# A change to a kernel

A Trainium2 kernel in Tile for eight cores. Each change is traced through the code before it is run; then its result is given, and at the end why.

## The inputs

From the reference program:

~~~python
D_MODEL = 1024
BATCH = 1
SEQ = 128
DEPTH = 2
DEC_BATCH = 1
DEC_SEQ = 1024
PAST_LEN = 256
GRID_W = 64
N_MIXERS = 2
N_HYENA = (DEPTH + 1) // 2
N_MLA = DEPTH // 2
EPS = 1e-6
HY_WIDTH = D_MODEL
SHORT_CONV = 3
FILTER_BANDS = 16
FILTER_EMB = 1 + 2 * FILTER_BANDS
FILTER_HIDDEN = 64
FAST_DECAY_PCT = 0.3
SLOW_DECAY_PCT = 1.5
DECAY_TARGET = 1e-2
N_HEADS = 16
Q_LORA = 384
KV_LORA = 256
QK_NOPE = 64
QK_ROPE = 32
V_HEAD = 64
ROPE_THETA = 10000.0
Q_BLOCK = 128
MLA_IN = Q_LORA + KV_LORA + QK_ROPE + N_HEADS * V_HEAD
kernel_name = 'hybrid_hyena_mla_diffusion_step'
_drawn_inputs = setup_float32
def setup_float32(seed: int = 0) -> dict:
    key = jax.random.key(0)
    ks = iter(jax.random.split(key, 40))
    f32 = jnp.float32
    def nrm(shape, s=1.0):
        return jax.random.normal(next(ks), shape, f32) * s
    D = D_MODEL
    return {
        'x_prompt': nrm((BATCH, SEQ, D)),
        'x_sample': nrm((DEC_BATCH, DEC_SEQ, D)),
        'cache_ckv': nrm((DEC_BATCH, N_MLA, PAST_LEN, KV_LORA)),
        'cache_kpe': nrm((DEC_BATCH, N_MLA, PAST_LEN, QK_ROPE)),
        'c': nrm((DEC_BATCH, D)),
        'c_ctx': nrm((D,)),
        'norm_w': 1.0 + nrm((DEPTH, D), 0.02),
        'ada_w': nrm((DEPTH, D, 3 * D), 0.5 * D ** -0.5),
        'ada_b': nrm((DEPTH, 3 * D), 0.02),
        'hy_w_in': nrm((N_HYENA, D, 4 * HY_WIDTH), D ** -0.5),
        'hy_conv_w': nrm((N_HYENA, SHORT_CONV, 3 * HY_WIDTH), 0.5),
        'hy_conv_b': nrm((N_HYENA, 3 * HY_WIDTH), 0.02),
        'hy_f_w1': nrm((N_HYENA, FILTER_EMB, FILTER_HIDDEN), FILTER_EMB ** -0.5),
        'hy_f_b1': nrm((N_HYENA, FILTER_HIDDEN), 0.02),
        'hy_f_freq': 1.0 + nrm((N_HYENA, FILTER_HIDDEN), 0.1),
        'hy_f_w2': nrm((N_HYENA, FILTER_HIDDEN, FILTER_HIDDEN), FILTER_HIDDEN ** -0.5),
        'hy_f_b2': nrm((N_HYENA, FILTER_HIDDEN), 0.02),
        'hy_f_w3': nrm((N_HYENA, FILTER_HIDDEN, 2 * HY_WIDTH), FILTER_HIDDEN ** -0.5),
        'hy_f_bias': nrm((N_HYENA, HY_WIDTH), 0.1),
        'hy_w_out': nrm((N_HYENA, HY_WIDTH, D), HY_WIDTH ** -0.5),
        'mla_w_in': nrm((N_MLA, D, MLA_IN), D ** -0.5),
        'mla_q_norm': 1.0 + nrm((N_MLA, Q_LORA), 0.02),
        'mla_w_qb': nrm((N_MLA, Q_LORA, N_HEADS * (QK_NOPE + QK_ROPE)), Q_LORA ** -0.5),
        'mla_kv_norm': 1.0 + nrm((N_MLA, KV_LORA), 0.02),
        'mla_w_kvb': nrm((N_MLA, KV_LORA, N_HEADS * (QK_NOPE + V_HEAD)), KV_LORA ** -0.5),
        'mla_w_o': nrm((N_MLA, N_HEADS * V_HEAD, D), (N_HEADS * V_HEAD) ** -0.5),
        'final_norm': 1.0 + nrm((D,), 0.02),
    }
def setup_float32(seed=0):
    import zlib
    import numpy as np
    out = dict(_drawn_inputs(seed))
    spreads = {}
    factors = {'cache_ckv': 8.0,
     'cache_kpe': 8.0,
     'norm_w': 2.977,
     'hy_conv_b': 8.0,
     'hy_f_b1': 8.0,
     'hy_f_freq': 8.0,
     'hy_f_b2': 8.0,
     'hy_f_bias': 3.347,
     'mla_q_norm': 8.0,
     'mla_kv_norm': 7.321,
     'final_norm': 7.588}
    for name, (base, spread) in spreads.items():
        noise = np.random.default_rng([zlib.crc32(name.encode()), seed]).standard_normal(out[name].shape)
        drawn = base * np.exp(spread * noise) if base else spread * noise
        out[name] = __import__('jax').numpy.asarray(drawn.astype(out[name].dtype))
    for name, factor in factors.items():
        out[name] = (out[name] * factor).astype(out[name].dtype)
    return out
def setup_inputs():
    return {k: jnp.asarray(v).astype(jnp.bfloat16) for k, v in setup_float32(0).items()}
~~~

## The kernel

This version passes the check below. Parts that the changes do not touch are left out, as marked.

~~~python
import math
import ml_dtypes
import numpy as np
import concourse.bass as bass
from concourse import mybir
from concourse.kernels.custom_comms.operand import get_peer_info
from concourse.libnrt import PhysicalAddress, logical_to_physical_core_id
from concourse.kernels.custom_comms.mesh import tile_mesh_allgather_device, tile_mesh_alltoall_device
AF = mybir.ActivationFunctionType
ALU = mybir.AluOpType
AX = mybir.AxisListType
BF = mybir.dt.bfloat16
H = mybir.dt.float16
F32 = mybir.dt.float32
G8 = [list(range(8))]
# ... lines 16 to 26 left out
def _consts():
# ... lines 28 to 46 left out
    P = np.stack(
        [
            np.cos(angp(k)) / 16.0,
            np.sin(angp(ks)) / 16.0,
            (np.cos(angp(k)) * wp).T,
            (np.sin(angp(ks)) * wp).T,
# ... lines 53 to 62 left out
    P = np.concatenate([P, ex[None]])
# ... lines 64 to 78 left out
    mx = math.log(1e-2) / 0.3
    mn = math.log(1e-2) / 1.5
    d = np.abs(np.linspace(mn, mx, 1024, dtype=np.float32)).reshape(8, 128)
# ... lines 82 to 99 left out
def kernel(tc, ins, outs):
    nc = tc.nc
    V, S, T, P = nc.vector, nc.scalar, nc.tensor, nc.gpsimd
# ... lines 103 to 108 left out
    with tc.sbuf_pool(name="main", bufs=1) as sb:
        def tl(shape, dt, name):
            return sb.tile(shape, dt, name=name)
        s1cm = tc.sbuf_pool(name="ph1", bufs=1)
        s1 = s1cm.__enter__()
        adaw = [s1.tile([128, 8, 384], BF, name="adaw%d" % l) for l in range(2)]
        small = tl([38, 128], BF, "small")
        small2 = tl([17, 128], BF, "small2")
        IB = tl([128, 2, 128], BF, "IB")
        PT = tl([128, 9, 128], H, "PT")
        IH = tl([128, 128], H, "IH")
# ... lines 120 to 130 left out
        xoA = s1.tile([80, 1024], BF, name="xoA", tag="xoA")
        xoB = s1.tile([64, 1024], BF, name="xoB", tag="xoB")
        coT = tl([128, 144], F32, "coT")
        wqb = tl([128, 3, 192], BF, "wqb")
        wkv = tl([128, 2, 256], BF, "wkv")
# ... lines 136 to 142 stand in the diff
            nc.sync.dma_start(out=xoB[:], in_=ins["x_sample"][0][c64b, :])
            for t_ in range(2):
                nc.sync.dma_start(
                    out=coT[64 + 32 * t_ : 96 + 32 * t_], in_=C["CO"][bass.ds(pid, 1), :, t_, :].rearrange("a p t -> (a p) t")
                )
# ... lines 148 to 151 left out
        def tab(nm):
            t_ = s1.tile([128, 4, 4, 512], H, name=nm, tag="tab", bufs=2)
            nc.sync.dma_start(out=t_[:], in_=C[nm][:])
# ... lines 155 to 157 left out
        man.__enter__()
# ... lines 159 to 174 left out
        ident = IH[:]
        altc, sgn = PT[:, 8, 0:1], PT[0:1, 8, :]
        rows = {"c": 0, "ab": 16, "nw": 22, "qn": 38, "kn": 41, "cw0": 43, "cw1": 46, "cw2": 49, "cb": 52}
        vecs = tl([128, 55], F32, "vecs")
        vec = lambda key, j=0: vecs[:, rows[key] + j : rows[key] + j + 1]
        epsc = tl([128, 1], F32, "epsc")
        V.memset(epsc[:], EPS)
        mhalf = tl([128, 1], F32, "mhalf")
        V.memset(mhalf[:], -0.5)
        e0 = tl([1, 128], H, "e0")
        V.memset(e0[:], 0.0)
        V.memset(e0[0:1, 0:1], 16.0)
        x1T = tl([128, 8, 144], H, "x1T")
        mods = tl([128, 2, 2, 24], F32, "mods")
        A = tl([128, 2, 2, 8], F32, "A")
        rcv = tl([128, 8, 144], H, "rcv")
        snd = tl([128, 8, 144], H, "snd")
        xoT = tl([128, 8, 144], BF, "xoT")
        big = tl([128, 4, 8, 144], H, "big")
        with tc.psum_pool(name="ps1", bufs=8) as ps:
            def pb(shape, dt, name):
                return ps.tile(shape, dt, name=name, tag="b")
            pv = pb([128, 38], BF, "pv")
            T.transpose(pv[:], small[:], identb[0:38, 0:38])
            V.tensor_copy(out=vecs[:, 0:38], in_=pv[:])
            sc = tl([128, 8, 2], H, "sc")
            S.activation(
                sc[:].rearrange("p k c -> p c k"), vecs[:, 0:16].rearrange("p (c k) -> p c k", c=2), AF.Silu
            )
            def ada_mine(l):
                pa = pb([128, 3, 2], F32, "pa")
                for b in range(3):
                    for k in range(8):
                        T.matmul(
                            pa[:, b, :], lhsT=adaw[l][:, k, b * 128 : (b + 1) * 128], rhs=sc[:, k, :],
                            start=(k == 0), stop=(k == 7),
                        )
                am = tl([128, 3, 2], F32, "am%d" % l)
# ... lines 213 to 215 left out
            ag = [tl([128, 8, 6], F32, "ag%d" % l) for l in range(2)]
# ... lines 217 to 220 left out
            def ada_mods(l):
                agv = ag[l][:].rearrange("p r (b c) -> p r b c", b=3)
                for cnd in range(2):
# ... lines 224 to 226 left out
                    V.scalar_tensor_tensor(
                        out=A[:, l, cnd, :], in0=mods[:, l, cnd, 8:16], scalar=1.0,
                        in1=vecs[:, rows["nw"] + 8 * l : rows["nw"] + 8 * l + 8], op0=ALU.add, op1=ALU.mult,
                    )
            zc = [(0, 512), (512, 512), (1024, 128)]
            ss = tl([128, 9], F32, "ss")
            rr = tl([128, 9], F32, "rr")
            hT = s1.tile([128, 8, 1152], H, name="hT", tag="hT")
            fv = tl([64, 8], F32, "fv")
# ... lines 236 to 242 left out
            nrm = tl([128, 6], F32, "nrm")
            xh, pxs = {}, {}
            def sq(a):
                jk = s1.tile([128, 1024], BF, name="jk", bufs=1)
                S.activation(jk[:], xr(a), AF.Square, scale=1.0 / 32, accum_out=ss[:, a : a + 1])
                P.tensor_tensor(out=ss[:, a : a + 1], in0=ss[:, a : a + 1], in1=epsc[:], op=ALU.add)
                P.tensor_tensor(out=rr[:, a : a + 1], in0=ss[:, a : a + 1], in1=mhalf[:], op=ALU.pow)
            def nt(a):
                xh[a] = s1.tile([128, 1024], H, name="xh", bufs=2)
                V.tensor_scalar(xh[a][:], xr(a), rr[:, a : a + 1], None, op0=ALU.mult)
                pxs[a] = pb([128, 8, 128], H, "px")
                for k in range(8):
                    T.transpose(pxs[a][:, k, :], xh[a][:, k * 128 : (k + 1) * 128], ident)
# ... lines 256 to 267 left out
            def La(i, b):
                o, w = zc[i]
                S.activation(hd[:, o : o + w], pf[i][:, 0:w], AF.Identity, scale=fv[:, 3:4], bias=fv[:, b : b + 1])
# ... lines 271 to 274 left out
            def L1s(i):
                o, w = zc[i]
                S.activation(nn[:, o : o + w], hd[:, o : o + w], AF.Sin, scale=6.283185)
                S.activation(hq[:, 0, o : o + w], hd[:, o : o + w], AF.Sin, scale=6.283185)
# ... lines 279 to 281 left out
            def L2s(i):
                o, w = zc[i]
                S.activation(h2[:, o : o + w], hd[:, o : o + w], AF.Sin, scale=6.283185)
# ... lines 285 to 288 left out
            def hhv(h, i):
                o, w = zc[i]
                oo = o if o < 1024 else 1028
                V.tensor_tensor(out=hh[:, h, oo : oo + w], in0=pf["h", h, i][:, 0:w], in1=dec[:, o : o + w], op=ALU.mult)
            def habs(h):
                jk = s1.tile([128, 1024], BF, name="jk", bufs=1)
                S.activation(jk[:], hh[:, h, 0:1024], AF.Abs, accum_out=nrm[:, h : h + 1])
                jk = s1.tile([128, 1024], BF, name="jk", bufs=1)
                S.activation(jk[:, 0:128], hh[:, h, 1028:1156], AF.Abs, accum_out=nrm[:, 2 + h : 3 + h])
            def hfold(h):
                for j, op in enumerate((ALU.add, ALU.subtract)):
# ... lines 300 to 341 left out
            bias = tl([128, 4], F32, "bias")
# ... lines 343 to 366 left out
            def pev(b, i):
                o, w = zc[i]
                kw = dict(bias=bias[:, b : b + 1]) if o < 1024 else {}
# ... lines 370 to 417 left out
            V.tensor_scalar(nrm[:, 0:4], nrm[:, 0:4], 16.0, None, op0=ALU.mult)
            V.tensor_scalar(nrm[:, 4:6], nrm[:, 1:4:2], -1.0, None, op0=ALU.mult)
            dg = s1.tile([128, 6, 128], H, name="dg")
            for i in range(6):
                V.tensor_scalar(dg[:, i, :], ident, nrm[:, i : i + 1], None, op0=ALU.mult)
# ... lines 423 to 432 left out
            for i in range(4):
                p = pb([128, 4, 128], F32, "pf")
                for j in range(4):
                    cs_ = slice(j * 128, (j + 1) * 128)
# ... lines 437 to 459 left out
            def spectrum(gs):
                for g, src, par, ri, edge in gs:
                    p = pb([128, 4, 128], F32, "pf")
                    for i in range(4):
                        for kt in range(4):
                            T.matmul(
                                p[:, i, :], lhsT=TH[:, g, kt, i * 128 : (i + 1) * 128], rhs=ffT[:, src, kt, :],
                                start=(kt == 0), stop=(kt == 3 and edge is None),
                            )
                        if edge is not None:
# ... lines 470 to 474 left out
            for kt in range(4):
                T.matmul(p[:], lhsT=altc, rhs=ffT[:, 0, kt, :], start=(kt == 0), stop=False)
# ... lines 477 to 480 left out
            for i in range(2):
                p = pb([128, 4, 128], H, "pf")
                for j in range(4):
                    T.transpose(p[:, j, :], uv[:, i, j * 128 : (j + 1) * 128], ident)
# ... lines 485 to 487 left out
            T.transpose(p[:], z[:, 1026:1154], ident)
# ... lines 489 to 504 left out
            P.tensor_tensor(out=Yp[:, 2, :], in0=Zp[:, 0, :], in1=Hp[:, 0, :], op=ALU.mult)
            P.tensor_tensor(out=Yp[:, 3, :], in0=Zp[:, 1, :], in1=Hp[:, 1, :], op=ALU.mult)
            P.tensor_tensor(out=Yp[:, 0, :], in0=Yp[:, 2, :], in1=Yp[:, 3, :], op=ALU.subtract)
            P.tensor_tensor(out=Yp[:, 2, :], in0=Zp[:, 0, :], in1=Hp[:, 1, :], op=ALU.mult)
            P.tensor_tensor(out=Yp[:, 3, :], in0=Zp[:, 1, :], in1=Hp[:, 2, :], op=ALU.mult)
# ... lines 510 to 513 left out
            m1 = s1.tile([128, 2, 512], H, name="m1", tag="xh", bufs=2)
            m2 = s1.tile([128, 2, 512], H, name="m2", tag="xh", bufs=2)
            def forward(g, src, par, ri):
                p = pb([128, 4, 128], F32, "pf")
                for i in range(4):
                    for kt in range(4):
                        T.matmul(
                            p[:, i, :], lhsT=TF[:, g, kt, i * 128 : (i + 1) * 128], rhs=uvT[:, src, kt, :],
                            start=(kt == 0), stop=(kt == 3),
                        )
                S.copy(out=ZZ[:, par, ri, :], in_=p[:].rearrange("p i c -> p (i c)"))
            def product(par):
                for ci, m_ in ((0, m1), (1, m2)):
                    h_ = HH[:, par] if (ci == 0 or par == 1) else HB[:]
                    V.tensor_tensor(
                        out=m_[:], in0=h_.rearrange("p r i c -> p r (i c)"),
                        in1=ZZ[:, par, ci, :].unsqueeze(1).to_broadcast([128, 2, 512]), op=ALU.mult,
# ... lines 531 to 539 left out
            for src, n_, o in ((xoA, 80, 0), (xoB, 64, 80)):
                px = pb([128, 8, 80], BF, "px")
                for k in range(8):
                    T.transpose(px[:, k, 0:n_], src[:, k * 128 : (k + 1) * 128], identb[0:n_, 0:n_])
                pxs[o] = px
            V.tensor_tensor(
                out=snd[:, :, 0:16], in0=pyp[:].rearrange("p (r t) -> p r t", r=8),
                in1=sgt[:, 1026:1154].rearrange("p (r t) -> p r t", r=8), op=ALU.mult,
# ... lines 548 to 550 left out
            for j in range(2):
                for dst, (ri, g) in ((pQ, ((1, 1), (0, 2))[j]), (pP, ((0, 0), (1, 3))[j])):
                    for mt in range(4):
                        T.matmul(
                            dst[:], lhsT=YY[:, j, ri, mt, :], rhs=TI[:, g, mt, :],
# ... lines 556 to 560 left out
            for h in range(2):
                yo = yy[:, 0, :] if h == 0 else yy[:, 1, ::-1]
                V.tensor_tensor(out=yo, in0=pP[:], in1=Qs[:], op=(ALU.add, ALU.subtract)[h])
                V.tensor_tensor(
                    out=snd[:, :, 16 + 64 * h : 80 + 64 * h], in0=yy[:, h, :].rearrange("p (r t) -> p r t", r=8),
                    in1=sgt[:, 512 * h : 512 * h + 512].rearrange("p (r t) -> p r t", r=8), op=ALU.mult,
                )
            tile_mesh_alltoall_device(tc, rcv[:], snd[:], replica_groups=G8)
            for src, n_, o in ((xoA, 80, 0), (xoB, 64, 80)):
                V.tensor_copy(out=xoT[:, :, o : o + n_], in_=pxs[o][:, :, 0:n_])
            ada_mods(1)
            for i, (l, c0) in enumerate(((0, 16), (1, None), (1, 0), (1, 16))):
                for cnd, o, w in ((1, 0, 16), (0, 16, 128)):
                    src = A[:, 1, cnd, :] if c0 is None else mods[:, l, cnd, c0 : c0 + 8]
                    (S.copy if i in (2, 3) else V.tensor_copy)(
                        out=big[:, i, :, o : o + w], in_=src.unsqueeze(2).to_broadcast([128, 8, w])
                    )
        s1cm.__exit__(None, None, None)
        latecm = tc.sbuf_pool(name="late", bufs=1)
        late = latecm.__enter__()
# ... lines 581 to 587 stand in the diff
            V.tensor_copy(out=t_, in_=rcv[0:1, 0, 0:1])
        nc.sync.dma_start(out=csT[:], in_=C["CS"][:])
        nc.sync.dma_start(out=wmg[:], in_=ins["mla_w_in"][0][:, 672:1696].rearrange("(k p) n -> p k n", p=128))
        kvg = tl2([128, 8, 3, 144], H, "kvg")
        qg = tl2([128, 8, 3, 144], H, "qg")
        sg2 = tl2([128, 8, 144], H, "sg2")
        groups = ((0, 80), (80, 64))
        gb = tl2([80, 1024], H, "gb")
        gall = tl2([128, 1024], H, "gall")
        x1t = tl2([80, 1024], H, "x1t")
        K = tl2([128, 2, 1408], H, "K")
        Q = tl2([128, 2, 1152], H, "Q")
        VV = tl2([128, 11, 4, 64], H, "VV")
        cT = tl2([128, 2, 256], H, "cT")
        wkn = tl2([128, 2, 128], BF, "wkn")
        wqn = tl2([128, 3, 128], BF, "wqn")
        wqr = tl2([128, 2, 3, 96], BF, "wqr")
        wrk = tl2([128, 8, 64], BF, "wrk")
        kv4 = wmi[:, :, 640:672].rearrange("p k (g t e) -> p k g t e", g=2, t=2)
        wr4 = wrk[:, :, 32:64].rearrange("p k (g t e) -> p k g t e", g=2, t=2)
        P.tensor_copy(out=wrk[:, :, 0:32], in_=wmi[:, :, 640:672])
        for g in range(2):
            P.tensor_scalar(wr4[:, :, g, 0, :], kv4[:, :, g, 1, :], -1.0, None, op0=ALU.mult)
            P.tensor_copy(out=wr4[:, :, g, 1, :], in_=kv4[:, :, g, 0, :])
        f2 = lambda t_: t_[:].rearrange("p s t -> p (s t)")
        f3 = lambda t_: t_[:].rearrange("p r s t -> p r (s t)")
        cccm = tc.collective(replica_groups=G8, shared_outs=[f3(kvg), f3(qg)], sems=2)
        cc = cccm.__enter__()
# ... lines 616 to 623 stand in the diff
            in_=wkv[:].rearrange("p k (h c) -> p k h c", h=2)[:, :, :, 0:64],
        )
        wq4 = wqb[:].rearrange("p k (h c) -> p k h c", h=2)
        P.tensor_copy(out=wqn[:].rearrange("p k (h c) -> p k h c", h=2), in_=wq4[:, :, :, 0:64])
        for h in range(2):
            c0 = 64 - 64 * h
            P.tensor_copy(out=wqr[:, 0, :, c0 : c0 + 32], in_=wq4[:, :, h, 64:96])
            for g in range(2):
                P.tensor_scalar(
                    wqr[:, 1, :, c0 + 16 * g : c0 + 16 * g + 8], wq4[:, :, h, 72 + 16 * g : 80 + 16 * g], -1.0, None,
                    op0=ALU.mult,
                )
                P.tensor_copy(
                    out=wqr[:, 1, :, c0 + 16 * g + 8 : c0 + 16 * g + 16], in_=wq4[:, :, h, 64 + 16 * g : 72 + 16 * g]
                )
        S.preload_act_table_set("natural_log_exp_and_others")
        s2cm = tc.sbuf_pool(name="ph2", bufs=1)
# ... lines 641 to 648 stand in the diff
            for d in range(2):
                T.transpose(p[:, d, a * 128 : (a + 1) * 128], cck[:, a, d * 128 : (d + 1) * 128], identb)
        V.tensor_copy(out=cT[:], in_=p[:])
        p = pb([128, 256], BF, "pt")
        for a in range(2):
            T.transpose(p[64:96, a * 128 : (a + 1) * 128], ckp[:, a, :], identb)
        V.tensor_copy(out=K[64:96, 0, 1024:1280], in_=p[64:96, :])
        V.tensor_copy(out=K[0:32, 1, 1024:1280], in_=p[64:96, :])
# ... lines 657 to 662 left out
        for mp in range(4):
            p = pb([128, 2, 144], F32, "po", "x")
            ms = slice(2 * mp, 2 * mp + 2)
# ... lines 666 to 673 left out
            xg = s2.tile([128, 2, 144], H, name="xg", bufs=2)
            V.tensor_tensor(out=xg[:], in0=p[:], in1=big[:, 0, ms, :], op=ALU.mult)
            V.tensor_tensor(out=x1T[:, ms, :], in0=xg[:], in1=xoT[:, ms, :], op=ALU.add)
            S.activation(sq[:, ms, :], x1T[:, ms, :], AF.Square)
            V.tensor_tensor(out=xa[:, ms, :], in0=x1T[:, ms, :], in1=big[:, 1, ms, :], op=ALU.mult)
        ssum(3)
        def rstd(out, p, n):
            S.activation(out, p, AF.Ln, scale=1.0 / n, bias=epsc[:])
            S.activation(out, out, AF.Exp, scale=-0.5)
        r1 = s2.tile([128, 144], F32, name="r1")
        r1b = s2.tile([128, 144], H, name="r1b")
        S.activation(r1[:], pss[:], AF.Ln, scale=1.0 / 1024, bias=epsc[:])
        S.activation(r1b[:], r1[:], AF.Exp, scale=-0.5)
        h2h = [s2.tile([128, 4, 144], H, name="h2%d" % hf) for hf in range(2)]
        for hf in range(2):
            ms = slice(4 * hf, 4 * hf + 4)
            V.tensor_tensor(
                out=h2h[hf][:], in0=xa[:, ms, :], in1=r1b[:].unsqueeze(1).to_broadcast([128, 4, 144]), op=ALU.mult
# ... lines 692 to 699 left out
        if True:
            lat, rl = {}, {}
            def lat_mm(key, c0, nt, tag):
                lat[key] = pb([128, nt, 144], F32, "po", tag)
                for i in range(nt):
                    mm(lat[key][:, i, :], lambda k: wmi[:, k, c0 + i * 128 : c0 + (i + 1) * 128])
# ... lines 706 to 708 left out
            def lat_norm(key, sq_, nt, out):
                pr = pb([128, 144], F32, "po", "v")
# ... lines 711 to 714 left out
                for i in range(nt):
                    V.scalar_tensor_tensor(
                        out=out[:, i, :], in0=lat[key][:, i, :], scalar=vec(key, i), in1=r[:], op0=ALU.mult, op1=ALU.mult
# ... lines 718 to 722 left out
            p = pb([128, 144], F32, "po", "x")
# ... lines 724 to 726 left out
            V.tensor_tensor(out=k1[64:128], in0=p[64:128], in1=coT[64:128], op=ALU.mult)
            V.tensor_copy(out=minek[64:96, 2, :], in_=k1[96:128])
            V.tensor_tensor(out=minek[64:96, 2, :], in0=k1[64:96], in1=minek[64:96, 2, :], op=ALU.add)
            n0 = cc.remote_dma_broadcast_einops(f3(kvg), f2(minek), remote_sem=cc.sems[0], repeat="R p f -> S p R f")
            cc.wait_inc(cc.sems[1], n1, acquire=[f3(qg)])
            cc.wait_inc(cc.sems[0], n0, acquire=[f3(kvg)])
        cccm.__exit__(None, None, None)
        ya1 = tl2([64, 8, 1024], BF, "ya1")
        for t_ in (wo[0:1, 0, 0:1], fnb[0:1, 0:1]):
            V.tensor_copy(out=t_, in_=minek[0:1, 1, 0:1])
        nc.sync.dma_start(out=wo[:], in_=ins["mla_w_o"][0].rearrange("(k p) n -> p k n", p=128))
        nc.sync.dma_start(out=fnb[:], in_=ins["final_norm"][:].partition_broadcast(128))
        gg = s2.tile([128, 8, 144], F32, name="gg")
        tg = s2.tile([128, 8, 144], F32, name="tg")
        def gate(mp):
            p = pb([128, 2, 144], F32, "po", "x")
            for i in range(2):
                m = 2 * mp + i
                mm(p[:, i, :], lambda k: wmg[:, k, m * 128 : (m + 1) * 128])
# ... lines 746 to 756 stand in the diff
                T.matmul(p[0:w, j, :], lhsT=big[:, 3, 4 * h + j, o : o + w], rhs=ident, start=True, stop=True)
            S.copy(out=dst[:, h * 512 : (h + 1) * 512], in_=p[0:w].rearrange("p j c -> p (j c)"))
        def xrow():
            p = pb([128, 8, 128], H, "po", "s")
            for k in range(8):
                T.transpose(p[0:80, k, :], x1T[:, k, 0:80], ident)
            S.copy(out=x1t[:], in_=p[0:80].rearrange("p k c -> p (k c)"))
        wog = late.tile([128, 8, 1024], H, name="wog", tag="wmg")
        def fold(*ks):
            for k in ks:
                P.tensor_tensor(out=wog[:, k, :], in0=wo[:, k, :], in1=gall[:], op=ALU.mult)
        o2 = [tl2([128, 8, w], H, "o2%d" % i) for i, (o, w) in enumerate(groups)]
        s3 = late
        stg = s3.tile([128, 3, 128], H, name="stg")
        def ksl(slot, o, w):
# ... lines 772 to 775 left out
            return stg[:, slot, o - 1280 : o - 1280 + w]
        def kexp(parts, tag):
            p = pb([128, 512], F32, "pt", tag)
            o0 = parts[0][0]
            w0 = sum(w for _, w in parts)
# ... lines 781 to 785 left out
            return p, o0, w0
        def kput(pk, h, eng):
            p, o0, w0 = pk
            r = slice(64 * h, 64 * h + 64)
            if eng is S:
                S.copy(out=K[r, h, o0 : o0 + w0], in_=p[r, 0:w0])
            else:
# ... lines 793 to 802 stand in the diff
            c0, cw = qsl[o]
            p = pb([128, 512], F32, "pt", "x")
            for k in range(3):
                T.matmul(p[:, 0:w], lhsT=wqn[:, k, :], rhs=qg[:, :, k, c0 : c0 + cw], start=(k == 0), stop=(k == 2))
            S.copy(out=Q[0:64, 0, o : o + w], in_=p[0:64, 0:w])
            S.copy(out=Q[64:128, 1, o : o + w], in_=p[64:128, 0:w])
        def qrope(o, w):
            c0, cw = qsl[o]
            for j in range(2 if o < 1024 else 1):
                p = pb([96, 512], F32, "pt", "s")
                for k in range(3):
                    T.matmul(
                        p[:, 0:w], lhsT=wqr[:, j, k, :], rhs=qg[:, :, k, c0 : c0 + cw], start=(k == 0), stop=(k == 2)
                    )
                if o < 1024:
                    V.tensor_tensor(out=qt1[:, j, :], in0=p[:], in1=csT[:, j, o : o + w], op=ALU.mult)
            for h in range(2):
                p0 = 64 - 64 * h
                if o < 1024:
                    (P if o else V).tensor_tensor(
                        out=Q[p0 : p0 + 32, h, o : o + w], in0=qt1[p0 : p0 + 32, 0, :], in1=qt1[p0 : p0 + 32, 1, :],
                        op=ALU.add,
                    )
                else:
                    V.tensor_copy(out=Q[p0 : p0 + 32, h, o : o + w], in_=p[p0 : p0 + 32, 0:w])
        wvv = wkv[:].rearrange("p k (h c) -> p k h c", h=2)
        def vexp(k0):
            kts = list(range(k0, min(k0 + 4, 11)))
            p = pb([128, 4, 2, 64], F32, "pt", "s")
            for i, kt in enumerate(kts):
                for k in range(2):
                    T.matmul(
                        p[:, i], lhsT=ksl(k, kt * 128, 128), rhs=wvv[:, k, :, 64:128], start=(k == 0), stop=(k == 1)
# ... lines 836 to 983 stand in the diff
        yb = [s3.tile([w, 1024], BF, name="y%d" % gi) for gi, (o, w) in enumerate(groups)]
        jk = s3.tile([80, 1024], BF, name="jk")
        x2 = s3.tile([80, 1024], F32, name="x2")
        sts = [s3.tile([w, 2], F32, name="sts%d" % gi) for gi, (o, w) in enumerate(groups)]
# ... lines 988 to 990 left out
        ) as cc:
            def send(gi):
                n = cc.remote_dma_broadcast_einops(r2[gi][:], o2[gi][:], remote_sem=cc.sems[gi], rearrange=a2a)
                cc.wait_inc(cc.sems[gi], n, acquire=[r2[gi][:]])
            def to_first(slot, dst, src):
                for arm in tc.SwitchCoreId([E.Pool], n=256):
# ... lines 997 to 1005 left out
                    if rank == 0:
                        cc.wait_inc(cc.sems[slot], sum(m.bit_count() for m in masks[1:]), acquire=[dst])
                    else:
                        cc.remote_dma(
                            dst[:, rank], src, remote_sem=cc.sems[slot], pid=pas[0].pnc, routing_id=pas[0].rid,
                            dma_engine_mask=masks[rank],
                        )
            def store(*pieces):
                for arm in tc.SwitchCoreId([E.SP], n=256):
                    if arm.logical % 8 == 0:
                        for dst, own, got in pieces:
                            dv = dst.rearrange("(r p) d -> p r d", r=8)
                            nc.sync.dma_start(out=dv[:, 0], in_=own)
                        for dst, own, got in pieces:
                            dv = dst.rearrange("(r p) d -> p r d", r=8)
                            nc.sync.dma_start(out=dv[:, 1:8], in_=got[:, 1:8])
            def ogate(gi):
                o, w = groups[gi]
                V.tensor_tensor(out=og[gi][:], in0=r2[gi][:], in1=sg2[:, :, o : o + w], op=ALU.mult)
            def rms(gi, parts):
                w = groups[gi][1]
                t_ = sts[gi]
                for src, c_, a_ in parts:
                    S.activation(jk[0:w, c_], src, AF.Square, scale=1.0 / 32, accum_out=t_[:, a_ : a_ + 1])
                if len(parts) == 2:
                    V.tensor_tensor(out=t_[:, 0:1], in0=t_[:, 0:1], in1=t_[:, 1:2], op=ALU.add)
                S.activation(t_[:, 0:1], t_[:, 0:1], AF.Ln, bias=epsc[0:w])
                S.activation(t_[:, 1:2], t_[:, 0:1], AF.Exp, scale=-0.5)
            w0 = groups[0][1]
            pf0 = s3.tile([80, 1024], H, name="pf0", tag="pf")
# ... lines 1036 to 1042 stand in the diff
                c_ = slice(n_ * 512, (n_ + 1) * 512)
                V.tensor_tensor(out=x2[:, c_], in0=pw[n_][:], in1=gb[:, c_], op=ALU.mult)
                V.tensor_tensor(out=x2[:, c_], in0=x2[:, c_], in1=x1t[:, c_], op=ALU.add)
            def states():
                for d, (slot, cw) in enumerate(((0, 128), (1, 128), (2, 32))):
                    p0 = 64 if slot == 2 else 0
                    p = pb([128, 128], H, "pt")
                    T.transpose(p[:, 0:cw], stg[p0 : p0 + cw, slot, :], ident[p0 : p0 + cw, p0 : p0 + cw])
                    sto = s3.tile([128, 128], BF, name="sto%d" % d)
                    V.tensor_copy(out=sto[:, 0:cw], in_=p[:, 0:cw])
                    if slot < 2:
# ... lines 1054 to 1077 stand in the diff
            t0_norm()
            to_first(2, ya[0], yb[0][:])
# ... lines 1080 to 1086 stand in the diff
                (outs[1][0][0:512, :], yb[0][16:80, :], ya[0][16:80]), (outs[0][0], yb[0][0:16, :], ya[0][0:16])
            )
# ... lines 1089 to 1096 stand in the diff
        pscm.__exit__(None, None, None)
        s2cm.__exit__(None, None, None)
        latecm.__exit__(None, None, None)
        man.__exit__(None, None, None)
~~~

## The check

Each version is built for the chip and then run in the instruction-level simulator with its race detector on. The run must end, and the outputs must be finite and agree with the reference within bounds. A version can fail by a data race, a semaphore race, a deadlock, NaN or inf, wrong values, a read of memory that it has not written, or a refusal by the build. The simulator fills memory that was never written with NaN and refuses most reads of bytes that still belong to an earlier tile. Tile gives a tile its slot at its first write; tiles of one tag take their slots in the order in which the code first writes them, while other ready work may be reordered; a deadlock over slots is found when the kernel is built.

## Change 1, to the kernel above

~~~diff
--- before.py
+++ after.py
@@ -136,7 +136,7 @@
         cck = tl([128, 2, 256], BF, "cck")
         ckp = tl([128, 2, 32], BF, "ckp")
         wout = tl([128, 8, 1024], BF, "wout")
-        wmi = tl([128, 8, 672], BF, "wmi")
+        wmi = sb.tile([128, 8, 672], BF, name="wmi", tag="wmi")
         def late_loads():
             nc.sync.dma_start(out=xoA[16:80, :], in_=ins["x_sample"][0][c64a, :])
             nc.sync.dma_start(out=xoA[0:16, :], in_=ins["x_prompt"][0][c16, :])
@@ -581,7 +581,7 @@
         def tl2(shape, dt, name):
             return late.tile(shape, dt, name=name)
         wmg = late.tile([128, 8, 1024], BF, name="wmg", tag="wmg")
-        csT = tl2([96, 2, 1024], F32, "csT")
+        csT = late.tile([96, 2, 1024], F32, name="csT", tag="csT")
         wo = tl2([128, 8, 1024], BF, "wo")
         fnb = tl2([128, 1024], BF, "fnb")
         for t_ in (csT[0:1, 0, 0:1], wmg[0:1, 0, 0:1]):
@@ -616,8 +616,6 @@
         P.memset(VV[:, :, 1:3, :], 1.0)
         P.memset(K[32:64, 1, :], 0.0)
         P.memset(Q[32:64, 1, :], 0.0)
-        P.memset(K[96:97, 0, :], 16.0)
-        P.memset(K[32:33, 1, :], 16.0)
         P.memset(wqr[:, :, :, 32:64], 0.0)
         P.tensor_copy(
             out=wkn[:].rearrange("p k (h c) -> p k h c", h=2),
@@ -641,8 +639,11 @@
         s2 = s2cm.__enter__()
         pscm = tc.psum_pool(name="ps2", bufs=1)
         ps = pscm.__enter__()
+        ps3 = []
         BUFS = {"s": 3, "x": 3, "v": 2}
         def pb(shape, dt, name, tag="s"):
+            if ps3:
+                return ps3[0].tile(shape, dt, name=name, tag="v" if tag == "v" else "g", bufs=2 if tag == "v" else 1)
             return ps.tile(shape, dt, name=name, tag=tag, bufs=BUFS[tag])
         p = pb([128, 2, 256], BF, "pt")
         for a in range(2):
@@ -746,11 +747,10 @@
             S.copy(out=gg[:, 2 * mp : 2 * mp + 2, :], in_=p[:])
         def gate_max():
             P.tensor_scalar(tg[:], gg[:], -80.0, None, op0=ALU.max)
-        def gate_fin():
-            S.activation(tg[:], tg[:], AF.Exp, scale=-1.0)
-            S.activation(tg[:], tg[:], AF.Ln, bias=1.0)
-            S.activation(tg[:], tg[:], AF.Exp, scale=-1.0)
-            P.tensor_tensor(out=sg2[:], in0=tg[:], in1=gg[:], op=ALU.mult)
+        def gate_fin(i):
+            S.activation(tg[:], tg[:], AF.Ln if i == 1 else AF.Exp, **(dict(bias=1.0) if i == 1 else dict(scale=-1.0)))
+            if i == 2:
+                P.tensor_tensor(out=sg2[:], in0=tg[:], in1=gg[:], op=ALU.mult)
         def grow(dst, o, w, h):
             p = pb([128, 4, 128], F32, "po", "s")
             for j in range(4):
@@ -793,10 +793,11 @@
                 V.tensor_copy(out=K[r, h, o0 : o0 + w0], in_=p[r, 0:w0])
         def krope(h):
             p0 = 64 - 64 * h
-            V.tensor_copy(
+            E_ = P if h else V
+            E_.tensor_copy(
                 out=K[p0 : p0 + 32, h, 0:1024].rearrange("p (r t) -> p r t", r=8), in_=kvg[64:96, :, 2, 16:144]
             )
-            V.tensor_copy(out=K[p0 : p0 + 32, h, 1280:1408], in_=stg[64:96, 2, :])
+            E_.tensor_copy(out=K[p0 : p0 + 32, h, 1280:1408], in_=stg[64:96, 2, :])
         qt1 = s2.tile([96, 2, 512], H, name="qt1")
         qsl = {0: (16, 64), 512: (80, 64), 1024: (0, 16)}
         def qexp(o, w):
@@ -836,148 +837,125 @@
                     )
             S.copy(out=VV[:, k0 : k0 + len(kts), 0:4:3, :], in_=p[:, 0 : len(kts)])
         scale = 1.0 / math.sqrt(96.0)
-        mx = s3.tile([128, 3, 18], F32, name="mx")
-        nm = s3.tile([128, 18], H, name="nm")
-        KQ = [(0, 97, 96), (0, 128, 32)]
-        def rowmax_steps(h, qts):
-            steps = []
-            lo, hi = (0, 96) if h == 0 else (0, 128)
-            i0 = h * 9 + qts[0]
-            n_ = len(qts)
-            if qts[0] == 8:
-                def go():
-                    p = pb([128, 128], F32, "pc")
-                    T.matmul(p[:], lhsT=Q[lo:hi, h, 1024:1152], rhs=K[lo:hi, h, 1280:1408], start=True, stop=True)
-                    V.tensor_reduce(mx[:, 0, i0 : i0 + 1], p[:], AX.X, ALU.max)
-                steps.append(go)
+        mx = s3.tile([128, 18], F32, name="mx")
+        nm = s3.tile([128, 18], F32, name="nm")
+        KQ = [(0, 96), (0, 128)]
+        KEYS = [((0, 512), (512, 512), (1024, 256)), ((0, 256), (256, 512), (768, 512))]
+        tiles = [(h, 4 * g + j) for g in range(2) for h in range(2) for j in range(4)]
+        tiles.insert(8, None)
+        col = lambda i: i if i < 9 else i + 1
+        blkpo = {}
+        def qk(i):
+            o = 1280 * (i % 2)
+            if tiles[i] is None:
+                for h in range(2):
+                    lo, hi = KQ[h]
+                    T.matmul(
+                        scp[:, o + 128 * h : o + 128 * h + 128], lhsT=Q[lo:hi, h, 1024:1152], rhs=K[lo:hi, h, 1280:1408],
+                        start=True, stop=True,
+                    )
+                return
+            h, qt = tiles[i]
+            lo, hi = KQ[h]
+            for k0, kw in KEYS[i % 2]:
+                T.matmul(
+                    scp[:, o + k0 : o + k0 + kw], lhsT=Q[lo:hi, h, qt * 128 : (qt + 1) * 128], rhs=K[lo:hi, h, k0 : k0 + kw],
+                    start=True, stop=True,
+                )
+        def soft(i):
+            o = 1280 * (i % 2)
+            c = col(i)
+            n_, w = (2, 128) if tiles[i] is None else (1, 1280)
+            V.tensor_reduce(
+                mx[:, c : c + n_], scp[:, o : o + n_ * w].rearrange("p (n w) -> p n w", n=n_), AX.X, ALU.max
+            )
+            V.tensor_scalar(nm[:, c : c + n_], mx[:, c : c + n_], -scale, None, op0=ALU.mult)
+            pieces = [(j * w, w, c + j) for j in range(n_)] if n_ == 2 else [(k0, kw, c) for k0, kw in ((0, 768), (768, 512))]
+            for k0, kw, cc_ in pieces:
+                S.activation(
+                    eS[:, i % 3, k0 : k0 + kw], scp[:, o + k0 : o + k0 + kw], AF.Exp, scale=scale, bias=nm[:, cc_ : cc_ + 1]
+                )
+            nb = n_ * w // 128
+            nc.sync.dma_start_transpose(out=eT[:, i % 4, 0:nb, :], in_=eS[:, i % 3, 0 : n_ * w])
+        def norm(po, c0, h, q0, qw):
+            n0, d0 = (0, 64) if h == 0 else (64, 0)
+            den = s3.tile([128, 512], F32, name="den", tag="den", bufs=2)
+            S.activation(den[n0 : n0 + 64, 0:qw], po[d0 : d0 + 64, c0 : c0 + qw], AF.Ln)
+            S.activation(den[n0 : n0 + 64, 0:qw], den[n0 : n0 + 64, 0:qw], AF.Exp, scale=-1.0)
+            if q0 == 1024:
+                dst = o2[0][:, :, 0:16]
+            elif q0 < 512:
+                dst = o2[0][:, q0 // 64 : (q0 + qw) // 64, 16:80]
             else:
-                for j, qt in enumerate(qts):
-                    for half in range(2):
-                        def go(qt=qt, i=h * 9 + qt, half=half):
-                            p = pb([128, 512], F32, "ps")
-                            T.matmul(
-                                p[:], lhsT=Q[lo:hi, h, qt * 128 : (qt + 1) * 128],
-                                rhs=K[lo:hi, h, 512 * half : 512 * half + 512], start=True, stop=True,
-                            )
-                            V.tensor_reduce(mx[:, half, i : i + 1], p[:], AX.X, ALU.max)
-                        steps.append(go)
-                    if j % 2 == 1:
-                        def go2(qt=qt, i=h * 9 + qt):
-                            p = pb([128, 2, 256], F32, "pc")
-                            for jj in range(2):
-                                q_ = qt - 1 + jj
-                                T.matmul(
-                                    p[:, jj, :], lhsT=Q[lo:hi, h, q_ * 128 : (q_ + 1) * 128],
-                                    rhs=K[lo:hi, h, 1024:1280], start=True, stop=True,
-                                )
-                            V.tensor_reduce(mx[:, 2, i - 1 : i + 1], p[:], AX.X, ALU.max)
-                        steps.append(go2)
-            def put_a():
-                if qts[0] != 8:
-                    for a in (1, 2):
-                        V.tensor_tensor(
-                            out=mx[:, 0, i0 : i0 + n_], in0=mx[:, 0, i0 : i0 + n_], in1=mx[:, a, i0 : i0 + n_], op=ALU.max
-                        )
-                V.tensor_scalar(nm[:, i0 : i0 + n_], mx[:, 0, i0 : i0 + n_], -1.0 / 16, None, op0=ALU.mult)
-            def put_b():
-                p = pb([128, 512], H, "pc")
-                r = KQ[h][2]
-                for j in range(n_):
-                    T.transpose(p[r : r + 1, j * 128 : (j + 1) * 128], nm[:, i0 + j : i0 + j + 1], ident)
-                V.tensor_copy(
-                    out=Q[r : r + 1, h, qts[0] * 128 : qts[0] * 128 + 128 * n_], in_=p[r : r + 1, 0 : 128 * n_]
-                )
-            return steps + [put_a, put_b]
-        pend = []
-        def pv_step():
-            blk, j, e = pend.pop(0)
-            h, q0, qw, kts = blk["h"], blk["q0"], blk["qw"], blk["kts"]
+                dst = o2[1][:, (q0 - 512) // 64 : (q0 - 512 + qw) // 64, :]
+            nr = qw // dst.shape[2]
+            V.tensor_tensor(
+                out=dst[n0 : n0 + 64], in0=po[n0 : n0 + 64, c0 : c0 + qw].rearrange("p (r t) -> p r t", r=nr),
+                in1=den[n0 : n0 + 64, 0:qw].rearrange("p (r t) -> p r t", r=nr), op=ALU.mult,
+            )
+        def pv(i):
+            if tiles[i] is None:
+                po = pb([128, 256], F32, "pv", "v")
+                for h in range(2):
+                    T.matmul(
+                        po[:, 128 * h : 128 * h + 128], lhsT=VV[:, 10, 2 * h : 2 * h + 2, :], rhs=eT[:, i % 4, h, :],
+                        start=True, stop=True,
+                    )
+                for h in range(2):
+                    norm(po, 128 * h, h, 1024, 128)
+                return
+            h, qt = tiles[i]
+            j = qt % 4
             if j == 0:
-                blk["po"] = pb([128, 512], F32, "pv", "v")
-            po = blk["po"]
-            T.matmul(
-                po[:, 0:qw], lhsT=VV[:, kts[j], 2 * h : 2 * h + 2, :], rhs=e[:, 0:qw],
-                start=(j == 0), stop=(j == len(kts) - 1),
-            )
-            if j == len(kts) - 1:
-                n0, d0 = (0, 64) if h == 0 else (64, 0)
-                den = s3.tile([128, 512], F32, name="den", tag="den", bufs=2)
-                S.activation(den[n0 : n0 + 64, 0:qw], po[d0 : d0 + 64, 0:qw], AF.Ln)
-                S.activation(den[n0 : n0 + 64, 0:qw], den[n0 : n0 + 64, 0:qw], AF.Exp, scale=-1.0)
-                if q0 == 1024:
-                    dst = o2[0][:, :, 0:16]
-                elif q0 < 512:
-                    dst = o2[0][:, q0 // 64 : (q0 + qw) // 64, 16:80]
-                else:
-                    dst = o2[1][:, (q0 - 512) // 64 : (q0 - 512 + qw) // 64, :]
-                nr = qw // dst.shape[2]
-                V.tensor_tensor(
-                    out=dst[n0 : n0 + 64], in0=po[n0 : n0 + 64, 0:qw].rearrange("p (r t) -> p r t", r=nr),
-                    in1=den[n0 : n0 + 64, 0:qw].rearrange("p (r t) -> p r t", r=nr), op=ALU.mult,
-                )
-        def attend(h, q0, qw, kts, side, burst=0):
-            lo, hi, _ = KQ[h]
-            blk = dict(h=h, q0=q0, qw=qw, kts=kts)
-            for j, kt in enumerate(kts):
-                p = pb([128, 512], F32, "px", "x")
+                blkpo[h, qt // 4] = pb([128, 512], F32, "pv", "v")
+            po = blkpo[h, qt // 4]
+            for kt in range(10):
                 T.matmul(
-                    p[:, 0:qw], lhsT=K[lo:hi, h, kt * 128 : (kt + 1) * 128], rhs=Q[lo:hi, h, q0 : q0 + qw],
-                    start=True, stop=True,
-                )
-                e = s3.tile([128, 512], H, name="e", tag="e", bufs=4)
-                S.activation(e[:, 0:qw], p[:, 0:qw], AF.Exp, scale=scale)
-                pend.append((blk, j, e))
-                if len(pend) > 2:
-                    pv_step()
-                for _ in range(2 if j < burst else 1):
-                    if side:
-                        side.pop(0)()
-            while side:
-                side.pop(0)()
-        def drain():
-            while pend:
-                pv_step()
-        V.tensor_copy(
+                    po[:, 128 * j : 128 * j + 128], lhsT=VV[:, kt, 2 * h : 2 * h + 2, :], rhs=eT[:, i % 4, kt, :],
+                    start=(kt == 0), stop=(kt == 9),
+                )
+            if j == 3:
+                norm(po, 0, h, 512 * (qt // 4), 512)
+        for o in (0, 512):
+            qexp(o, 512), qrope(o, 512)
+        krope(0)
+        P.tensor_copy(
             out=stg[:].rearrange("p j (r t) -> p j r t", r=8), in_=kvg[:, :, :, 0:16].rearrange("p r j t -> p j r t")
         )
-        krope(0)
-        qexp(0, 512), qrope(0, 512)
+        krope(1)
         pk = [kexp(((0, 512),), "x"), kexp(((512, 512),), "x"), kexp(((1024, 256), (1280, 128)), "x")]
         kput(pk[0], 0, S), kput(pk[1], 0, V), kput(pk[2], 0, S)
-        kput(pk[0], 1, S), kput(pk[1], 1, S), kput(pk[2], 1, S)
-        blocks = [(0, [0, 1]), (0, [2, 3]), (1, [0, 1, 2, 3]), (0, [4, 5, 6, 7]), (1, [4, 5, 6, 7])]
-        stp = [rowmax_steps(h, q) for h, q in blocks]
-        fill = [
-            lambda: vexp(0), lambda: gate(0), lambda: vexp(4), lambda: vexp(8), lambda: qexp(1024, 128),
-            lambda: gate(1), lambda: qrope(1024, 128), lambda: gate(2),
-        ]
-        for st in stp[0]:
-            st()
-            if fill:
-                fill.pop(0)()
-        while fill:
-            fill.pop(0)()
-        KT = list(range(10))
-        att = lambda i, side, burst=0: attend(
-            blocks[i][0], blocks[i][1][0] * 128, 128 * len(blocks[i][1]), KT, side, burst
-        )
-        pr_ = [rowmax_steps(h, [8]) for h in range(2)]
-        att(
-            0,
-            [stp[1][0], lambda: krope(1)] + stp[1][1:5] + [lambda: gate(3), gate_max, stp[1][5], lambda: grow(gall, 16, 128, 0)]
-            + pr_[0][:2] + [stp[1][6], lambda: grow(gall, 16, 128, 1)], 6,
-        )
-        att(
-            1,
-            stp[2][:4] + [pr_[0][2], lambda: fold(0, 1)] + stp[2][4:8] + pr_[1][:2] + stp[2][8:11] + [pr_[1][2], stp[2][11]],
-            6,
-        )
-        attend(0, 1024, 128, [10], [])
-        attend(1, 1024, 128, [10], [])
-        att(
-            2,
-            [lambda: qexp(512, 512), lambda: qrope(512, 512), lambda: fold(2, 3, 4, 5, 6, 7), gate_fin] + stp[3], 7,
-        )
+        kput(pk[0], 1, S), kput(pk[1], 1, V), kput(pk[2], 1, S)
+        pscm.__exit__(None, None, None)
+        pscm = tc.psum_pool(name="ps3", bufs=1)
+        ps3.append(pscm.__enter__())
+        scp = ps3[0].tile([128, 2560], F32, name="scp", tag="sc", bufs=1)
+        eS = late.tile([128, 3, 1280], H, name="eS", tag="csT")
+        eT = sb.tile([128, 4, 10, 128], H, name="eT", tag="wmi")
+        LAG = 4
+        sides = {
+            0: [lambda: vexp(0)],
+            1: [lambda: vexp(4)],
+            2: [lambda: vexp(8), lambda: grow(gall, 16, 128, 0)],
+            3: [lambda: qexp(1024, 128), lambda: qrope(1024, 128)],
+            4: [lambda: grow(gall, 16, 128, 1), lambda: gate(0), lambda: fold(0, 1)],
+            5: [lambda: gate(1)],
+            6: [lambda: gate(2)],
+            7: [lambda: gate(3), gate_max, lambda: fold(2, 3, 4, 5)],
+            8: [lambda: gate_fin(0)],
+            9: [lambda: gate_fin(1)],
+            10: [lambda: gate_fin(2), lambda: fold(6, 7)],
+            11: [lambda: grow(gb, 0, 80, 0)],
+            12: [lambda: grow(gb, 0, 80, 1)],
+            13: [xrow],
+        }
+        for i in range(17):
+            qk(i)
+            soft(i)
+            if i >= LAG:
+                pv(i - LAG)
+            for f in sides.get(i, ()):
+                f()
         r2 = [s3.tile([128, 8, w], H, name="r2%d" % gi) for gi, (o, w) in enumerate(groups)]
         og = [s3.tile([128, 8, w], H, name="og%d" % gi) for gi, (o, w) in enumerate(groups)]
         ya = [wout[0:80], ya1[:]]
@@ -1036,7 +1014,7 @@
             pw = {}
             def t0_mm(n_):
                 c_ = slice(n_ * 512, (n_ + 1) * 512)
-                pw[n_] = pb([w0, 512], F32, "pw")
+                pw[n_] = pb([w0, 512], F32, "pw", "v")
                 for k in range(8):
                     T.matmul(pw[n_][:], lhsT=og[0][:, k, :], rhs=wo[:, k, c_], start=(k == 0), stop=(k == 7))
             def t0_res(n_):
@@ -1054,24 +1032,25 @@
                         nc.sync.dma_start(out=outs[2][0, 0][:, slot * 128 : (slot + 1) * 128], in_=sto[:])
                     else:
                         nc.sync.dma_start(out=outs[3][0, 0], in_=sto[:, 0:32])
-            att(3, stp[4][:4] + [lambda: send(0)] + stp[4][4:] + [lambda: grow(gb, 0, 80, 0), lambda: grow(gb, 0, 80, 1), xrow], 4)
-            ogate(0)
             def t0_norm():
                 for n_ in range(2):
                     c_ = slice(512 * n_, 512 * n_ + 512)
                     P.tensor_tensor(out=pf0[:, c_], in0=x2[:, c_], in1=fnb[0:w0, c_], op=ALU.mult)
                 rms(0, [(x2[:, 512 * n_ : 512 * n_ + 512], slice(512 * n_, 512 * n_ + 512), n_) for n_ in range(2)])
                 V.tensor_scalar(yb[0][:], pf0[:], sts[0][:, 1:2], None, op0=ALU.mult)
-            att(4, [states], 0)
-            drain()
+            send(0)
+            for i in range(17 - LAG, 17):
+                pv(i)
             send(1)
+            ogate(0)
             t0_mm(0), t0_mm(1)
-            p1 = [pb([64, 512], F32, "pw", "x") for n_ in range(2)]
+            p1 = [scp[0:64, 512 * n_ : 512 * n_ + 512] for n_ in range(2)]
             for k in range(8):
                 T.matmul(
                     p1[k // 4][:, (k % 4) * 128 : (k % 4 + 1) * 128], lhsT=x1T[:, k, 80:144], rhs=ident,
                     start=(k % 4 == 0), stop=False,
                 )
+            states()
             t0_res(0)
             ogate(1)
             t0_res(1)
@@ -1080,7 +1059,7 @@
             for n_ in range(2):
                 for k in range(8):
                     T.matmul(
-                        p1[n_][:], lhsT=og[1][:, k, :], rhs=wog[:, k, n_ * 512 : n_ * 512 + 512],
+                        p1[n_], lhsT=og[1][:, k, :], rhs=wog[:, k, n_ * 512 : n_ * 512 + 512],
                         start=False, stop=(k == 7),
                     )
             store(
@@ -1089,8 +1068,8 @@
             pf1 = s3.tile([64, 1024], H, name="pf1", tag="pf")
             for n_ in range(2):
                 c_ = slice(512 * n_, 512 * n_ + 512)
-                V.tensor_tensor(out=pf1[:, c_], in0=p1[n_][:], in1=fnb[0:64, c_], op=ALU.mult)
-            rms(1, [(p1[n_][:], slice(512 * n_, 512 * n_ + 512), n_) for n_ in range(2)])
+                V.tensor_tensor(out=pf1[:, c_], in0=p1[n_], in1=fnb[0:64, c_], op=ALU.mult)
+            rms(1, [(p1[n_], slice(512 * n_, 512 * n_ + 512), n_) for n_ in range(2)])
             V.tensor_scalar(yb[1][:], pf1[:], sts[1][:, 1:2], None, op0=ALU.mult)
             to_first(3, ya[1], yb[1][:])
             store((outs[1][0][512:1024, :], yb[1][:], ya[1]))
~~~

### Trace

1. Hunks, in order.
- `wmi` gets an explicit tag "wmi" in pool `sb`.
- `csT` gets an explicit tag in pool `late`.
- The memsets of K[96], K[32] (constant 16.0) go.
- `pb` diverts to `ps3` once that list is filled, with tags "v" (2) and "g" (1).
- `gate_fin` is split into three calls.
- `krope(1)` moves to Pool.
- The attention is rewritten: `scp` (2560 F32), `eS` (3 slots, tag csT), `eT` (4 slots, tag wmi), `qk`/`soft`/`norm`/`pv`, `LAG = 4`, `sides`.
- In the tail, `t0_mm` uses "v", `p1` becomes views of `scp`, and the last `pv` calls sit between `send(0)` and `send(1)`.

2. PSUM space. `scp` is 2560·4 = 10240 bytes = 5 banks; "v" takes 2 and "g" 1, together 8. The old pool held 3+3+2 and is exited first. It fits exactly.

3. Do the score matmuls cross a bank? Even tiles: 0–512, 512–1024, 1024–1280, in banks 0, 1, 2. Odd tiles, base 1280: 1280–1536 in bank 2, 1536–2048 in bank 3, 2048–2560 in bank 4. Each stays inside one bank. Bank 2 is shared by even and odd tiles, so PE may write one half while VectorE or ScalarE is due to read the other. Tile orders any same-bank pair of two engines within a tensor, so this costs time only. Each score matmul is a complete group with `start=True`, so clearing the bank's bits loses no pending sum.

4. Is the softmax shift still right without the extra rows? `KQ = [(0, 96), (0, 128)]` leaves out row 96 for h=0. For h=1, row 32 of K and Q now falls under the retained memsets `K[32:64, 1, :]` and `Q[32:64, 1, :]` of zero. The shift is `nm = -scale*mx`, given as `bias`, with `scale=scale`: exp(scale·(s−max)). Columns: i=0 gives 0, i=8 gives 8 and 9, i=9 gives 10, i=16 gives 17; `mx` has 18. All agree.

5. Slot reuse in SBUF. `eS` is 3·1280·2 = 7680 bytes against csT's 2·1024·4 = 8192; the last reads of csT are in `qrope(512, 512)`, ahead of the loop, and `qrope(1024, 128)` skips the csT branch. `eT` is 4·10·128·2 = 10240 against wmi's 8·672·2 = 10752; wmi's printed readers are the latent matmuls and the `wrk` copies, all earlier. Both first writes can get their slots.

6. The transposing DMA takes float16 from SBUF to SBUF on the sync queue, 128 partitions, a legal dtype and issuer by the Trainium skill's DMA page. All these transposes use one queue. That page warns of transposes beside remote writes; Tile serializes transposes against this core's sends. Arrivals from other cores are not settled by the printed lines.

7. Does `eT` with four slots cover a lag of four? The writer is `out=eT[:, i % 4, 0:nb, :]` in `soft(i)`; the reader is `rhs=eT[:, i % 4, kt, :]` in `pv`, called as `pv(i - LAG)`. The loop body is `qk(i)`, `soft(i)`, then `if i >= LAG: pv(i - LAG)`.
- i=0..3: slots 0..3 get tiles 0..3; no `pv`.
- i=4: `soft(4)` writes slot 4%4 = 0 with tile 4 (h=1, qt 0). Then `pv(0)` reads slot 0%4 = 0, so tile 0 (h=0, qt 0) is multiplied from tile 4's probabilities. Tile 0's are gone and were never read.

8. Could Tile's ordering rescue it? Dependencies follow the order in which the code issues accesses: the write of slot 0 for tile 4 precedes the read in `pv(0)`, a RAW edge. The read is therefore made to wait for the overwriting transpose on every schedule. There is no race, only the wrong data.

9. Middle and last trips. i=8: `soft(8)` writes two blocks into slot 0 (nb = 256/128 = 2); `pv(4)` then reads kt 0–1 from the prompt tile and kt 2–9 from tile 4. i=12: `pv(8)` reads blocks 0, 1 of slot 0, now tile 12's. i=16: `pv(12)` reads tile 16. After the loop `pv(13)`..`pv(16)` read slots 1, 2, 3, 0, which hold their own tiles. So `pv(0)` to `pv(12)` all use foreign or mixed probabilities, 13 of 17.

10. Do those values stay finite? Every block read has been written by then: slots 0–3 were filled whole by tiles 0–3. The weights are exps of at most about 1; where the blocks read include the row's maximum, positive sums feed the `Ln` through the ones columns of VV, and `norm` divides by the sum of the same weights. Where the sums are positive the result is finite but is a different mix of V rows, going to `o2`, then `og`, then the output projection, for all of the first half and much of the second. It also reaches the prompt tile. A deviation that wide should exceed any reasonable bound.

11. `fold(0, 1)` at i=4 writes `wog`, which shares tag "wmg", before `gate(1)`..`gate(3)` read `wmg`. Is this a slot cycle? The gates need PE, the "g" bank and a ScalarE copy into `gg`; none depends on `wog`. As other ready work may be reordered, the gates can run, release `wmg` and then free the fold. Left-out lines (`man`) could restrict that reordering, so a deadlock remains a smaller possibility.

12. Tail. `p1` uses columns 0–512 and 512–1024 of `scp`, banks 0 and 1, after the last scores are read; `start` on k=0 and k=4 once per bank, with later columns finding clear bits. `t0_mm` takes two "v" tiles after the last block's `norm`. `states` takes "g". These hold.

13. Weighing. The four-slot `eT` overwritten one step before its read is certain on every schedule, and no printed line closes it. The fold order is only a possible deadlock. The forecast is a run that ends with finite, wrong outputs.

Verdict before the run: it gives wrong values (chance of passing: 3 in 100).

### Result

The version read memory that it had not written, or went out of bounds.

~~~text
concourse.bass_interp.WorkerFailure: Worker process crashed during simulation: 1 (exit code 1), 2 (exit code 1), 3 (exit code 1), 4 (exit code 1), 5 (exit code 1), 6 (exit code 1), 7 (exit code 1), 8 (exit code 1)
Worker 1 raised RuntimeError: Attempt to read data for sbuf tensor stg_1364 (id: 147) accessed memory that's potentially conflicting with
- TH_238 (line 153, id: 58)
(The other workers' errors are in this exception's `raised`, and on stderr.)
~~~

## Trying a fix

The message says that a read of `stg` (id 147) met bytes still held by `TH` (id 58, allocated at line 153 in `tab`), a tile of the closed pool `s1`. The change calls `krope(0)` before the `P.tensor_copy` with `out=stg[:]`. `krope` reads `stg[64:96, 2, :]` for K columns 1280 to 1408, and that copy is the first write of `stg`. Before the change the copy came first. No step of the trace found this. The copy must precede both `krope` calls; moving it cures the first and keeps both engine choices. A second read takes bytes of the wrong tile: as step 7 found, `soft(i)` refills slot `i % 4` before `pv(i - 4)` reads it. Lag 3 reads slot `(i + 1) % 4`, and needs no larger `eT`.

~~~diff
--- before.py
+++ after.py
@@ -919,8 +919,8 @@
         for o in (0, 512):
             qexp(o, 512), qrope(o, 512)
-        krope(0)
         P.tensor_copy(
             out=stg[:].rearrange("p j (r t) -> p j r t", r=8), in_=kvg[:, :, :, 0:16].rearrange("p r j t -> p j r t")
         )
+        krope(0)
         krope(1)
         pk = [kexp(((0, 512),), "x"), kexp(((512, 512),), "x"), kexp(((1024, 256), (1280, 128)), "x")]
@@ -933,5 +933,5 @@
         eS = late.tile([128, 3, 1280], H, name="eS", tag="csT")
         eT = sb.tile([128, 4, 10, 128], H, name="eT", tag="wmi")
-        LAG = 4
+        LAG = 3
         sides = {
             0: [lambda: vexp(0)],
~~~

Every printed read of `stg` now follows its write. With lag 3, `pv(0)` runs at i=3, after `vexp(8)` at i=2 has completed VV, and the tail runs tiles 14 to 16. `pv(8)` at i=11 still precedes `send(0)`. No space total changes, and the build already accepted the slot order of `wog`. The unproved parts are the block layout of the transposing DMA and its meeting with remote writes, which the first fault hid. A pass is likely. Chance of passing: 77 in 100.

The patched version passed the check.

The pass confirms that the fill ahead of `krope(0)` clears the refused read, and that `LAG = 3` gives right outputs; no run tested the lag hunk alone, and the patched version was not run on a chip. The pass also bears out the block layout of the transposing DMA; how its transposes meet arrivals from other cores on a chip stays open. The patch cures both faults. It gives up one trip of the change's lag of four between a tile's scores and its `pv`. Calling `pv(i - LAG)` ahead of `soft(i)` would be another place to mend, one that keeps `LAG = 4`.

## Why change 1 failed

The decisive rule comes from the check's description: most reads of bytes that still belong to an earlier tile are refused, this one among them. Before the change, a `V.tensor_copy` into `stg` stood ahead of `krope(0)`. A dependency tracker that follows code order sees no write before the swapped read; the later fill can only be ordered after it.

The `eT` fault falls under the same ordering: a read gets the last write ahead of it in code order.

A chip would be harmed, by the code: `K[64:96, 0, 1280:1408]`, the rope part of head 0's prompt keys, would be taken from leftover bytes, so head 0's prompt scores would be wrong.

The trace in hindsight. The place that stopped the run was visited by no step. Step 1 recorded only "`krope(1)` moves to Pool" and missed that `krope(0)` and the fill of `stg` swapped places; step 4 then treated K's rows as settled and asked only about the shift. The diff showed otherwise: the old `V.tensor_copy(` into `stg` and `krope(0)` were removed in one order and added in the other.

Step 7 holds on recount, and so does the count in step 9 of 13 of 17 calls that read a foreign or mixed tile. No run shows that fault by itself: the refused read comes before the loop, and the patched version removes both. Step 13 was false in ranking it first and in forecasting a run that ends: the `stg` read is equally certain and earlier. That its deviation exceeds the bounds is likely, not run. The deadlock that steps 11 and 13 left possible did not occur: the patched version keeps `fold(0, 1)` at i=4 and passed.

To carry over. When a change reorders a fill and a helper that is called nearby, open the helper's body and check that every tile it reads has a write ahead of the call, since a dependency tracker that follows code order will not move a later fill in front of it.
